# Modulated hybrid layer: recurrent heads, convolution branch and gated feed-forward network

A Trainium2 kernel in Tile, and a series of changes to it. Each change is traced through the code, then its result is given.

The kernel computes one layer on a 2048 by 512 activation: normalised input projections, a recurrent branch and a convolution branch, an output projection with a gated residual, and a gated feed-forward network. Weights stream from DRAM, `split` turns each block into a high and a low part, and `products` sums three matmuls per weight tile in PSUM. Feed-forward row tiles 4 to 43 use block sums from `make_u` in `pair_products`, and the down projection runs in four chunks of 11 tiles that alternate between two slot groups in `place`. Every operation is a node of `Program` that names what it reads and writes; `P.schedule()` gives the order in which the nodes are issued. On-chip buffers are tiles in named slots with `bufs=1`, so each new tile of a slot needs the release of the one before.

## The inputs

The reference program's inputs, by name, type and shape:

~~~text
x_prompt: float32 [1, 256, 2048]
x_sample: float32 [1, 256, 2048]
c_prompt: float32 [1, 2048]
c_sample: float32 [1, 2048]
w_ada: float32 [1, 2048, 12288]
b_ada: float32 [1, 12288]
norm1_g: float32 [1, 2048]
w_in: float32 [1, 2048, 6496]
mu_shift: float32 [1, 3424]
w0_decay: float32 [1, 2, 1024]
w2_decay: float32 [1, 2, 64, 1024]
a0: float32 [1, 1024]
a2: float32 [1, 64, 1024]
g2_gate: float32 [1, 160, 1024]
k_k: float32 [1, 1024]
k_a: float32 [1, 1024]
r_k: float32 [1, 16, 64]
lnx_g: float32 [1, 1024]
lnx_b: float32 [1, 1024]
conv_w: float32 [1, 3, 1024]
w_out: float32 [1, 2048, 2048]
norm2_g: float32 [1, 2048]
w_ffn_gate: float32 [1, 2048, 5632]
w_ffn_up: float32 [1, 2048, 5632]
w_ffn_down: float32 [1, 5632, 2048]
norm_f_g: float32 [2048]
~~~

## The kernel

This version passes the check below. Parts that the changes do not touch are left out, as marked.

~~~python
from collections import defaultdict
from contextlib import ExitStack
import heapq
import numpy as np
import concourse.bass as bass
import concourse.tile as tile
from concourse import mybir
from concourse._compat import with_exitstack
F32 = mybir.dt.float32
F32R = mybir.dt.float32r
AF = mybir.ActivationFunctionType
ALU = mybir.AluOpType
D = 2048
KT = D // 128
T = 512
TQ = 256
RW = 1024
NPAIR = 8
DFF = 5632
FT = DFF // 128
NCH = 4
FCH = FT // NCH
RMS_EPS = 1e-6
LNX_EPS = 64e-5
KAPPA = float(np.exp(-0.5))
G0 = 7
CLOCK_WINDOW, COLD, HOT = 3.413333, 0.4, 0.75
WINDOW, LEAST = 3.8, 0.45
LOOK, LOOK_PRIO = 0.15, 8
LAST_OUT, LAST_DOWN, FIRST_FFN = 4, 4, 4
ADA0 = ((0, 1), (1, 1)) + tuple((k, 2) for k in range(2, 14, 2)) + ((14, 1), (15, 1))
ADA_AT = ((0, 1, 2), (3, 4), (5,), (6,), (7,), (8,), (), ())
ADA_PE, ADA_LATE = (9, 10, 11), (12, 13, 14, 15)
P_MU, P_W0F, P_W0B, P_A0, P_KK, P_KA, P_RK, P_LG, P_LB = 0, 27, 35, 43, 51, 59, 67, 75, 83
P_CONV, P_N1, P_N2, P_NF, P_BADA, P_C = 91, 115, 131, 147, 163, 259
NP = 291
C_ID, C_STR, C_INC, C_I32, C_TWO, C_ONE, C_SEL, C_EVEN, C_ODD, C_UNIT, C_LO = (
    0, 128, 192, 256, 288, 352, 353, 355, 356, 357, 389)
NC = 391
class Slot:
    of = {}
    def __init__(self, name, pool, cols):
        self.name, self.pool, self.cols = name, pool, cols
        self.acc = []
        Slot.of[name] = self
        self.cur = self.base = None
        self.psum = name[0] == "b" and name[1:].isdigit()
class VT:
    def __init__(self, slot, dtype=F32, name=None):
        self.slot, self.dtype, self.name = slot, dtype, name or slot.name
        self.t = None
    def ap(self):
        if self.t is None:
            s = self.slot
            self.t = s.pool.tile([128, s.cols], self.dtype, tag=s.name, name=self.name, bufs=1)
        return self.t
    def v(self):
        return V(self, 0, 128, np.arange(self.slot.cols), ())
# ... lines 59 to 93 left out
    def __init__(self, vt, p0, p1, idx, ops):
        self.vt, self.p0, self.p1, self.idx, self.ops = vt, p0, p1, idx, ops
    def __getitem__(self, key):
        if not isinstance(key, tuple):
            key = (key,)
        a, b, _ = key[0].indices(self.p1 - self.p0)
        idx = self.idx[key[1:]] if len(key) > 1 else self.idx
        return V(self.vt, self.p0 + a, self.p0 + b, idx, self.ops + (("get", key),))
    def rearrange(self, pat, **kw):
        return V(self.vt, self.p0, self.p1, _rearr(self.idx, pat, kw), self.ops + (("rearrange", pat, kw),))
    def to_broadcast(self, shape):
        return V(self.vt, self.p0, self.p1, np.broadcast_to(self.idx, shape[1:]), self.ops + (("bc", shape),))
    def bitcast(self, dt):
        return V(self.vt, self.p0, self.p1, self.idx, self.ops + (("bit", dt),))
# ... lines 108 to 119 left out
    def region(self):
        bits = np.zeros(self.vt.slot.cols, np.uint8)
        bits[self.idx.ravel()] = 1
        return self.vt, self.p0, self.p1, int.from_bytes(np.packbits(bits).tobytes(), "big")
class Scratch:
    def __init__(self, t):
        self.t, self.slot = t, Slot("dram", None, 1)
        self.slot.cur = self
    def view(self, fn, r0=0, r1=1):
        return ScratchView(self, fn, r0, r1)
class ScratchView:
    def __init__(self, s, fn, r0, r1):
        self.s, self.fn, self.r0, self.r1 = s, fn, r0, r1
    def ap(self):
        return self.fn(self.s.t)
    def region(self):
        return self.s, self.r0, self.r1, 1
def R(x):
    return x.ap() if isinstance(x, (V, ScratchView)) else x
class Program:
    SAME = {"pe": 0.0, "act": 0.145, "dve": 0.13, "pool": 0.12, "sp": 0.0}
    @classmethod
    def latency(cls, a, b):
        if a == b:
            return cls.SAME[a]
        return 0.18 if b == "pe" else 0.2 if a == "pe" else 0.13
    def __init__(self):
        self.nodes = []
        self.hold = None
# ... lines 149 to 276 left out
TABLES = {AF.Exp: ("exp",), AF.Tanh: ("sig", "exp", "silu"), AF.Sigmoid: ("sig",), AF.Silu: ("silu",),
          AF.Sqrt: ("sqrt",)}
@with_exitstack
def hymba_layer_kernel(ctx: ExitStack, tc: tile.TileContext, xT, par, cst, w_ada0, w_ada1, w_in0, w_in1,
                       w_lora, w_out, w_gu0, w_gu1, w_down, yT):
    nc = tc.nc
    P = Program()
    add = P.add
    def pe(mms, prio, after=()):
        def price(m):
            cols, n = m[1].idx.size, m[3]
            if m[6]:
                return n / 2400.0 + 0.0133
            if cols > 64:
                return 0.124 if m[1].p1 - m[1].p0 <= 64 else max(0.218, n / 597.0)
            if cols > 32:
                return max(0.081, 0.0277 + n / 1200.0)
            return max(0.037, 0.0205 + n / 2400.0, min(0.056, 0.03 + n / 2400.0))
        cost = sum(price(m) for m in mms)
        rows = sum((1 if m[6] else 4) * m[3] / 2400.0 * (m[1].p1 - m[1].p0) * m[1].idx.size
                   for m in mms) / (16384 * cost)
        def fn():
            return [nc.tensor.matmul(R(out), lhsT=R(l), rhs=R(r), start=start, stop=stop)
                    for out, l, r, n, start, stop, one in mms]
        add("pe", cost, fn, [m[1] for m in mms] + [m[2] for m in mms] + list(after), [m[0] for m in mms], prio,
            table=mms[0][6],
            rows=rows)
    def mm(out, l, r, n, start=True, stop=True):
        return (out, l, r, n, start, stop, False)
    def tr(items, prio):
        def fn():
            return [nc.tensor.transpose(R(out), R(i), R(idn)) for out, i, idn in items]
        add("pe", (0.003 + items[0][0].idx.size / 1200.0) * len(items), fn,
            [i[1] for i in items] + [items[0][2]], [i[0] for i in items], prio)
    def held(out):
        return 0.1 * (out.p1 - out.p0 < 128)
    def act(out, in_, func, n, prio, scale=1.0, bias=0.0):
        ex = [x for x in (scale, bias) if isinstance(x, V)]
        add("act", (0.05 if in_.vt.slot.psum else 0.095) + n / 1200.0 + 0.09 * len(ex) + held(out),
            lambda: nc.scalar.activation(out=R(out), in_=R(in_), func=func, scale=R(scale), bias=R(bias)),
            [in_] + ex, [out], prio, table=TABLES.get(func))
    def acopy(out, in_, n, prio, scale=1.0):
        act(out, in_, AF.Copy, n, prio, scale=scale)
    def tt(out, a, b, op, n, prio, eng="dve"):
        e = nc.vector if eng == "dve" else nc.gpsimd
        add(eng, 0.07 + n / 960.0 + held(out) if eng == "dve" else 0.1 + n / 445.0,
            lambda: e.tensor_tensor(out=R(out), in0=R(a), in1=R(b), op=op), [a, b], [out], prio)
    def stt(out, a, s, b, op0, op1, n, prio, eng="dve"):
        e = nc.vector if eng == "dve" else nc.gpsimd
        add(eng, 0.07 + n / 960.0 + 0.06 * isinstance(s, V) if eng == "dve" else 0.1 + n / 720.0,
            lambda: e.scalar_tensor_tensor(out=R(out), in0=R(a), scalar=R(s), in1=R(b), op0=op0, op1=op1),
            [a, b, s], [out], prio)
    def ts(out, a, s1, op0, n, prio, s2=None, op1=None, fast=True, eng="dve"):
        e = nc.vector if eng == "dve" else nc.gpsimd
        def fn():
            if s2 is None:
                return e.tensor_scalar(out=R(out), in0=R(a), scalar1=R(s1), scalar2=None, op0=op0)
            return e.tensor_scalar(out=R(out), in0=R(a), scalar1=R(s1), scalar2=R(s2), op0=op0, op1=op1)
        cost = 0.07 + n / (1920.0 if fast else 960.0) if eng == "dve" else 0.1 + n * 0.0036
        cost += 0.06 * (isinstance(s1, V) + isinstance(s2, V)) + held(out)
        add(eng, cost, fn, [a, s1, s2], [out], prio)
    def recip(out, a, n, prio):
        add("dve", (0.08 if n < 64 else -0.06) + n / 120.0,
            lambda: nc.vector.reciprocal(out=R(out), in_=R(a)), [a], [out], prio)
    def scan(out, m, x, prio):
        add("dve", 1.13, lambda: nc.vector.tensor_tensor_scan(
            out=R(out), data0=R(m), data1=R(x), initial=0.0, op0=ALU.mult, op1=ALU.add), [m, x], [out], prio)
    def pset(out, val, n, prio):
        add("pool", 0.1 + n * 0.001, lambda: nc.gpsimd.memset(R(out), val), [], [out], prio)
    def dma(out, in_, nbytes, prio, eng="sp", after=()):
        e = nc.sync if eng == "sp" else nc.gpsimd
        cost = (0.65 if prio in (S_PRE, S_FIN) else 0.45) if eng == "sp" else 1.04
        add(eng, cost, lambda: e.dma_start(R(out), R(in_)), [in_, *after], [out], prio, nbytes=nbytes)
    def tr32(out, in_, n, prio):
        add("dve", 0.37 if n == 256 else 0.05 + n / 560.0, lambda: nc.vector.transpose(R(out), R(in_)), [in_], [out], prio)
    S_SPLIT, S_EVAC, S_CORE, S_FIN, S_PRE, S_MISC, S_ADA, S_MAIN = 0, 1, 2, 3, 4, 5, 8, 9
    S_HEAD, S_REV = 2, S_CORE
    cp = ctx.enter_context(tc.tile_pool(name="const", bufs=1))
    gp = ctx.enter_context(tc.tile_pool(name="arena", bufs=1))
    pp = ctx.enter_context(tc.tile_pool(name="banks", bufs=1, space=bass.MemoryType.PSUM))
    drp = ctx.enter_context(tc.tile_pool(name="dram", bufs=1, space=bass.MemoryType.DRAM))
    def const(name, cols, dt=F32):
        return VT(Slot(name, cp, cols), dt).v()
# ... lines 360 to 391 left out
    two = [cs[:, C_TWO + 32 * j:C_TWO + 32 * j + 32] for j in range(2)]
    ones = cs[:, C_ONE:C_ONE + 1]
    unit = cs[:, C_UNIT:C_UNIT + 32]
    selq = cs[:, C_SEL:C_SEL + 2]
    def pcol(base, i):
        return pm[:, base + i:base + i + 1]
    def fwd(v):
        return v.rearrange("p (q t) -> p q t", q=2)
    def rev(v):
        return fwd(v)[:, :, ::-1]
    wcount = {"raw": 0, "hl": 0, "ada": 0}
    ada_ring = [g[i] for i in (13, 14, 15, 18, 19, 20)]
    def split(src, n, keep=None):
        h = hl[wcount["hl"] % len(hl)]
        if keep:
            h = keep.pop(0)
        else:
            wcount["hl"] += 1
        hi, lo = h[:, 0:n], h[:, 512:512 + n]
        acopy(hi, src, n, S_SPLIT)
        tt(lo, src, hi.bitcast(F32), ALU.subtract, n, S_SPLIT)
        return hi, lo
    def load(src, prio=S_EVAC, kind="raw", nbytes=1 << 19, cols=1024):
        ring = raw0 if kind == "raw" else ada_ring
        t = ring[wcount[kind] % len(ring)][:, 0:cols]
        wcount[kind] += 1
        dma(t, src, nbytes, prio)
        return t
    def products(hi, lo, ah, al, ps, first, last, done):
        n = ah.idx.size
        pe([(ps, hi, ah, n, first, False, True), (ps, hi, al, n, False, False, True),
            (ps, lo, ah, n, False, last, True)], S_MAIN)
        if done is not None:
            done()
    def stream(blocks, tiles, upto=None, at=None, prio=S_EVAC, keep=None):
        at = at if at is not None else {"i": 0}
        while at["i"] < (len(tiles) if upto is None else upto):
            i = at["i"]
            if i % 8 == 0:
                at["raw"] = load(blocks(i // 8), prio)
            if i % 4 == 0:
                c = 128 * (i % 8)
                at["hl"] = split(at["raw"][:, c:c + 512], 512, keep)
            w = slice(128 * (i % 4), 128 * (i % 4) + 128)
            products(at["hl"][0][:, w], at["hl"][1][:, w], *tiles[i])
            at["i"] += 1
    bctr = {"n": 0}
    def next_bank(n=2):
        bctr["n"] += 1
        return bank[bctr["n"] % n]
    def mtile(acts, ps, done, t0=0, t1=T):
        n = len(acts)
        return [(acts[k][:, t0:t1], acts[k][:, T + t0:T + t1], ps, k == 0, k == n - 1,
                 (lambda: done(ps)) if k == n - 1 else None) for k in range(n)]
    def rms(sqacc, ps, psb, out, rs, prio, w0=0, w1=4):
        n = w1 - w0
        pe([mm(ps[:, w:w + 1], sqacc[:, 128 * w:128 * w + 128], ones, 1) for w in range(w0, w1)], prio)
        var, r, t = (rs[:, 4 * i + w0:4 * i + w1] for i in range(3))
        ts(var, ps[:, w0:w1], RMS_EPS, ALU.add, n, prio, fast=False)
        act(r, var, AF.Sqrt, n, prio)
        recip(r, r, n, prio)
        newton(r, var, t, n, prio)
        pe([mm(psb[:, 128 * w:128 * w + 128], r[:, w - w0:w - w0 + 1].to_broadcast([128, 128]), ident, 128)
            for w in range(w0, w1)], prio)
        if out is not None:
            acopy(out, psb, T, prio)
    def newton(r, var, t, n, prio):
        tt(t, r, r, ALU.mult, n, prio)
        tt(t, t, var, ALU.mult, n, prio)
        ts(t, t, -0.5, ALU.mult, n, prio, 1.5, ALU.add)
        tt(r, r, t, ALU.mult, n, prio)
    def sumsq(x, tmp, acc, first, prio):
        n = x.idx.size
        if first:
            act(acc, x, AF.Square, n, prio)
        else:
            act(tmp, x, AF.Square, n, prio)
            tt(acc, acc, tmp, ALU.add, n, prio)
    dma(cs, cst, 512 * NC, S_SPLIT)
    dma(pm, par, 148992, S_SPLIT)
    pset(e_rms, RMS_EPS, 1, S_SPLIT)
    pset(e_lnx, LNX_EPS, 1, S_SPLIT)
    pset(cmask, 1.0, T, S_MISC)
    pset(cmask[:, ::64], 0.0, 8, S_MISC)
    cin = pm[:, P_C:P_C + 32].rearrange("p (k q) -> p k q", q=2)
    act(sil, cin, AF.Silu, 32, S_SPLIT)
    def spread_sil():
        pset(sil32, 0.0, 512, S_SPLIT)
        acopy(sil32[:, :, 0:2], sil, 32, S_SPLIT)
    spread_sil()
    mu = pm[:, P_MU:P_MU + 27]
    ts(mue, mu, cs[:, C_EVEN:C_EVEN + 1], ALU.mult, 27, S_MISC)
    ts(muo, mu, cs[:, C_ODD:C_ODD + 1], ALU.mult, 27, S_MISC)
    ts(omu, mu, -1.0, ALU.mult, 27, S_MISC, 1.0, ALU.add)
    ts(oka, pm[:, P_KA:P_KA + 8], -1.0, ALU.mult, 8, S_MISC, 1.0, ALU.add)
    ts(ba1[:, 0:16], pm[:, P_BADA + 16:P_BADA + 32], 1.0, ALU.add, 16, S_MISC)
    ts(ba1[:, 16:32], pm[:, P_BADA + 64:P_BADA + 80], 1.0, ALU.add, 16, S_MISC)
    hn = [VT(s, F32R).v() for s in r1s]
    xt = [g[k // 2][:, T * (k % 2):T * (k % 2) + T] for k in range(KT)]
    rst, sqa = g[8][:, 0:T], g[8][:, T:2 * T]
    accs = [bank[i] for i in (0, 1, 2, 3, 4, 5, 7)]
    def ada_mm(ps, ws, k0, prio):
        n = ws[0].idx.size
        pe([mm(ps[32 * i:32 * i + 32, 0:n], sil32[:, k0 + i, :], w, n, k0 == 0, k0 + 4 == KT)
            for i, w in enumerate(ws)], prio)
    def ada_sum(ps, ar, pt, n, prio):
        acopy(ar, ps[:, 0:n], n, prio)
        pe([mm(pt[32 * e:32 * e + 32, 2 * j:2 * j + 2], ar[:, 128 * j + 32 * e:128 * j + 32 * e + 32], selq, 2,
               j == 0, j == n // 128 - 1) for j in range(n // 128) for e in range(4)], prio)
    def ada_blocks(k0, nk):
        n = 256 * nk
        for kk in range(0, KT, 4):
            b = 4 * k0 + kk // 4 * nk
            t = [load(w_ada0[b + i], S_CORE, "ada") for i in range(nk)]
            ada_mm(bank[6], [t[i * nk // 4][:, n * (i % (4 // nk)):n * (i % (4 // nk)) + n] for i in range(4)],
                   kk, S_CORE)
    def ada_mod(k0, nk):
# ... lines 509 to 515 left out
        for k in range(k0, k0 + nk):
# ... lines 517 to 521 left out
            tt(hn[k][:, T:], f, hn[k][:, 0:T].bitcast(F32), ALU.subtract, T, S_EVAC)
    def head_tiles(acts, accs, done):
        n = len(accs)
        return [(acts[k][:, 0:T], acts[k][:, T:2 * T], accs[m], k == 0, k == len(acts) - 1,
                 (lambda m=m: done(m)) if k == len(acts) - 1 else None) for k in range(len(acts)) for m in range(n)]
    def load_x():
        for j in range(8):
            dma(g[j].rearrange("p (k t) -> p k t", k=2),
                xT[256 * j:256 * j + 256, :].rearrange("(k p) t -> p k t", p=128), 1 << 19, S_SPLIT)
        for k in range(KT):
            sumsq(xt[k], g[9][:, 512 * (k % 2):512 * (k % 2) + 512], sqa, k == 0, S_CORE)
        rms(sqa, bank[5], bank[5], rst, rs4, S_CORE)
        for k in range(KT):
            tt(xt[k], xt[k], rst, ALU.mult, T, S_CORE)
    def shift(ps, i, out, prio):
        act(out, ps, AF.Copy, T, prio, scale=omu[:, i:i + 1])
        o, p = fwd(out), fwd(ps)
        stt(o[:, :, 1:], p[:, :, :TQ - 1], mue[:, i:i + 1], o[:, :, 1:], ALU.mult, ALU.add, T, prio)
        stt(o[:, :, :TQ - 1], p[:, :, 1:], muo[:, i:i + 1], o[:, :, :TQ - 1], ALU.mult, ALU.add, T, prio)
# ... lines 541 to 543 left out
    def rkv_done(p, j):
        return lambda ps: shift(ps, 3 + 3 * p + j, rkv[j], S_EVAC)
# ... lines 546 to 550 left out
    def parts(out, x, rows, mask):
        o, x = out[0:rows], x[0:rows]
        acopy(o, x, T, S_EVAC)
        stt(o, o.bitcast(F32), cs[0:rows, C_LO + mask:C_LO + mask + 1], x, ALU.mult, ALU.add, T, S_EVAC)
    ycat = [Scratch(drp.tile([128, T], F32, name=f"yc{i}")) for i in range(16)]
    def all_of(s):
        return s.view(lambda t: t)
    cc, cz = g[22][:, 0:T], g[22][:, T:2 * T]
    def conv_c(ps):
        acopy(cc, ps, T, S_EVAC)
    def conv_x(ps):
        tt(cz, cc, ps, ALU.mult, T, S_EVAC)
    def conv_b(i):
        def f(ps):
            act(cc, cz, AF.Copy, T, S_EVAC, scale=pcol(P_CONV + 8, i))
            o, z = fwd(cc), fwd(cz)
            stt(o[:, :, 1:], z[:, :, :TQ - 1], pcol(P_CONV, i), o[:, :, 1:], ALU.mult, ALU.add, T, S_EVAC)
            stt(o[:, :, :TQ - 1], z[:, :, 1:], pcol(P_CONV + 16, i), o[:, :, :TQ - 1], ALU.mult, ALU.add, T, S_EVAC)
            tt(cc, cc, ps, ALU.mult, T, S_EVAC)
            dma(all_of(ycat[8 + i]), cc, 1 << 18, S_EVAC)
        return f
    def head_done(m):
        if m < 3:
            shift(accs[m], m, lr[m], S_EVAC)
            if m == 0:
                for h in range(2):
                    a, b = slice(64 * h, 64 * h + 64), slice(64 - 64 * h, 128 - 64 * h)
                    act(lt[h][a], lr[0][a], AF.Tanh, T, S_EVAC)
                    dma(lt[h][b], lt[h][a], 1 << 17, S_EVAC)
                    parts(lw[h], lt[h], 128, 0)
            elif m == 1:
                acopy(lt[2][0:64], lr[1][0:64], T, S_EVAC)
                dma(lt[2][64:128], lt[2][0:64], 1 << 17, S_EVAC)
                parts(lw[2], lt[2], 128, 0)
                act(lt[3][64:96], lr[1][64:96], AF.Sigmoid, T, S_EVAC)
                for i in range(2):
                    dma(lt[3][32 * i:32 * i + 32], lt[3][64:96], 1 << 16, S_EVAC)
                parts(lg[2], lt[3], 96, 1)
            else:
                act(lr[2], lr[2], AF.Sigmoid, T, S_EVAC)
                acopy(lg[0], lr[2], T, S_EVAC)
                tt(lg[1], lr[2], lg[0].bitcast(F32), ALU.subtract, T, S_EVAC)
        elif m < 6:
            rkv_done(0, m - 3)(accs[m])
        else:
            conv_c(accs[m])
    head, at = head_tiles(hn, accs, head_done), {"i": 0}
    for i, (k0, nk) in enumerate(ADA0):
        ada_blocks(k0, nk)
        if i == 0:
            load_x()
        else:
            stream(lambda i: w_in0[i], head, G0 * ADA0[i - 1][0], at, S_HEAD)
        ada_mod(k0, nk)
    stream(lambda i: w_in0[i], head, at=at, prio=S_HEAD)
    def ada_rest(gi, slots=None, prio=S_ADA):
        ps = bank[5 if slots is None else 6]
        if slots is not None:
            ws = [VT(s).v()[:, 0:1024] for s in slots]
            for b, w in enumerate(ws):
                dma(w, w_ada1[gi, b], 1 << 19, S_ADA)
            for b in range(0, KT // 2, 2):
                ada_mm(ps, [ws[b + i // 2][:, 512 * (i % 2):512 * (i % 2) + 512] for i in range(4)], 2 * b, prio)
            ada_sum(ps, tmp(), ps, T, S_MISC)
        else:
            for kk in range(KT):
                w = wide["aw"][:, 512 * (kk % 2):512 * (kk % 2) + 512]
                dma(w, w_ada1[gi, kk // 2, :, 512 * (kk % 2):512 * (kk % 2) + 512], 1 << 18, S_ADA,
                    after=[hn[KT - 1]] if gi == 0 and kk < 2 else [])
                for q in range(2):
                    c = wide["aacc"][:, T * q:T * q + T]
                    if kk == 0:
                        ts(c, w, sil[:, kk, q:q + 1], ALU.mult, T, S_ADA)
                    else:
                        stt(c, w, sil[:, kk, q:q + 1], c, ALU.mult, ALU.add, T, S_ADA)
            a = wide["aacc"].rearrange("p (q j e i) -> p e q j i", q=2, j=4, e=4)
            pe([mm(ps[32 * e:32 * e + 32, 128 * q:128 * q + 128], unit, a[:, e, q], 128)
                for q in range(2) for e in range(4)], S_MISC)
            tr32(asum, ps[:, 0:256], 256, S_MISC)
        kind, k0 = 2 + gi // 4, 4 * (gi % 4)
        m = ps[:, 0:8].rearrange("p (j q) -> p j q", q=2)
        if slots is None:
            m = asum.rearrange("p (q j i) -> p j q i", q=2, j=4)[:, :, :, 0]
        o = md[:, kind, k0:k0 + 4, :]
        c = ba1[:, 16 + k0:20 + k0] if kind == 4 else pm[:, P_BADA + 16 * kind + k0:P_BADA + 16 * kind + k0 + 4]
        tt(o, m, c[:, :, None].to_broadcast([128, 4, 2]), ALU.add, 8, S_MISC)
        if kind == 4:
            tt(o, o, pm[:, P_N2 + k0:P_N2 + k0 + 4][:, :, None].to_broadcast([128, 4, 2]), ALU.mult, 8, S_MISC)
    H = [slice(0, 64), slice(64, 128)]
    SLOT_B, SLOT_K = (0, 1), (1, 0)
    LQ = [[g[2 * h + d][:, 0:512].rearrange("p (c x) -> p c x", c=8) for d in range(2)] for h in range(2)]
    LR = [[g[2 * h + d][:, 512:1024].rearrange("p (c x) -> p c x", c=8) for d in range(2)] for h in range(2)]
    FE = [g[6 + d].rearrange("p (a c x) -> p a c x", a=2, c=8) for d in range(2)]
    KEY = [g[8 + d].rearrange("p (c h x) -> p c h x", c=8, h=2) for d in range(2)]
    XZ = g[12][:, 0:1024].rearrange("p (u x) -> p u x", u=16)
    X, Z = XZ[:, :, 0:32], XZ[:, :, 32:64]
    BK = [g[8 + d].rearrange("p (c s t) -> p c s t", c=8, s=2) for d in range(2)]
    SV = [g[10 + h].rearrange("p (d c x) -> p d c x", d=2, c=8) for h in range(2)]
    E = [g[14][:, 520 * d:520 * d + 520].rearrange("p (c t) -> p c t", c=8) for d in range(2)]
    UI = g[12][:, 0:1024].rearrange("p (s t) -> p s t", s=32)
    W = g[14][:, 0:512].rearrange("p (s t) -> p s t", s=32)
    AD = g[14][:, 512:1024].rearrange("p (u t) -> p u t", u=16)
    PZ = g[14][:, 512:1024].rearrange("p (u x) -> p u x", u=16)
    TM = g[15][:, 0:256]
    RHS = g[15][:, 0:256].rearrange("p (d q x) -> p d q x", d=2, q=2)
    S0 = g[15][:, 256:512].rearrange("p (d q x) -> p d q x", d=2, q=2)
    AO = g[15][:, 512:1024].rearrange("p (u t) -> p u t", u=16)
# ... lines 658 to 664 left out
    def cbank():
        cb["n"] += 1
        return bank[2 + cb["n"] % 3]
    def head_sums(ps, x, n, prio):
        m = 128 // n
        pe([mm(ps[32 * w:32 * w + 32, 0:n], two[j], x[:, 128 * w + n * j:128 * w + n * j + n], n, j == 0, j == m - 1)
            for j in range(m) for w in range(4)], prio)
    hrow = {n: Scratch(drp.tile([2, T], F32, name=f"hr{n}")) for n in ("pre", "bon", "mean", "var")}
    vrow, vrev = (Scratch(drp.tile([T, 128], F32, name=n)) for n in ("vrow", "vrev"))
    def spread(name, row, out, prio):
        for h in range(2):
            dma(hrow[name].view(lambda t, h=h: t[h:h + 1, :].rearrange("h (j t) -> (h j) t", t=row.idx.size), h, h + 1),
                row[h::row.idx.size // 4, :], 2048, prio)
        for h in range(2):
            dma(out[64 * h:64 * h + 64], hrow[name].view(lambda t, h=h: t[h:h + 1, :].to_broadcast([64, T]), h, h + 1),
                1 << 17, prio)
    def low_rank(p):
# ... lines 682 to 717 left out
    def core(p):
        A = S_CORE
# ... lines 720 to 726 left out
        def values(d, h, a, b, c):
            def src(t):
                t = t.rearrange("(c r) f -> r c f", r=64)[:, :, 64 * h:64 * h + 64]
                return t[:, c - b + a + 1:c + 1][:, ::-1] if d else t[:, c:c + b - a]
            dma(SV[h][H[1 - h], d, a:b, :], (vrow, vrev)[d].view(src), (b - a) << 14, S_REV)
# ... lines 732 to 802 left out
        F, S = [slice(64 * h, 64 * h + 32) for h in range(2)], [slice(64 * h + 32, 64 * h + 64) for h in range(2)]
# ... lines 804 to 812 left out
        DQ = [(d, q) for d in range(2) for q in range(2)]
        for n in range(4):
            def sv(h, d, q):
                return SV[h][:, d, (4 * q + n - 1) % 8 if h == 0 else 4 * q + n, :]
            def y_out(h, d, q):
                t0 = 256 * q + 64 * (3 - n if d else n)
                return yb[H[h], t0:t0 + 64]
# ... lines 820 to 878 left out
    def w_in_tiles(done):
        b0 = wb["n"]
        wb["n"] += 2
        stream(lambda i: w_in1[b0 + i], mtile(hn, next_bank(), done))
# ... lines 883 to 886 left out
    def load_y(i, dst, prio):
        y = dst[:, T:].bitcast(F32)
        if i != NPAIR - 1:
            dma(y, all_of(ycat[i]), 1 << 18, prio)
        else:
            y = y0
        acopy(dst[:, 0:T], y, T, prio)
        tt(dst[:, T:], y, dst[:, 0:T].bitcast(F32), ALU.subtract, T, prio)
    def gated_add(kind, m):
        def f(ps):
            for q in range(2):
                s = slice(TQ * q, TQ * q + TQ)
                stt(x1[m][:, s], ps[:, s], md[:, kind, m, q:q + 1], x1[m][:, s], ALU.mult, ALU.add, TQ, S_EVAC)
        return f
    def gated_half(kind, m, q):
        def f(ps):
            s = slice(TQ * q, TQ * q + TQ)
            stt(x1[m][:, s], ps, md[:, kind, m, q:q + 1], x1[m][:, s], ALU.mult, ALU.add, TQ, S_EVAC)
            sumsq(x1[m][:, s], tmp()[:, s], sqa2[:, s], False, S_EVAC)
        return f
    def halves(blocks, acts, done, tiles, last, slots, norm, at):
        kept = [VT(x, F32R).v() for x in slots]
        for q in range(2):
            part = []
            for m in range(KT - last, KT):
                part += mtile(acts, next_bank(5)[:, 0:TQ], done(m, q), TQ * q, TQ * q + TQ)
            if q == 0:
                stream(blocks, tiles, at=at)
                stream(blocks, tiles + part, at=at, keep=list(kept))
            else:
                for i, t in enumerate(part):
                    w = 128 * (i % 4)
                    products(kept[i // 4][:, w:w + 128], kept[i // 4][:, 512 + w:640 + w], *t)
            norm(q, slice(TQ * q, TQ * q + TQ))
# ... lines 921 to 923 left out
    for p in range(NPAIR):
# ... lines 925 to 927 left out
        else:
            for i in range(8):
                load_y(8 + i, yc[i], S_EVAC)
            for m in range(KT):
                dma(x1[m], xT[128 * m:128 * m + 128, :], 1 << 18, S_EVAC)
            tiles = []
            for m in range(KT):
                tiles += mtile(yc, next_bank(), gated_add(2, m))
            stream(lambda i: w_out[0, i], tiles)
        P.hold = len(P.nodes) - 1 if p else None
        for gi in ADA_AT[p]:
            ada_rest(gi)
# ... lines 940 to 947 left out
    tq = {"n": 0}
    def tmp():
        tq["n"] += 1
        return tmpq[tq["n"] % len(tmpq)]
    accs2 = [bank[i] for i in (0, 1, 2, 3, 4, 6)]
    rst2, sqa2 = bank[7], g[23][:, T:2 * T]
    for i in range(8):
        load_y(i, yr[i], S_EVAC)
    def out_done(m):
        def f(ps):
            gated_add(2, m)(ps)
            save_x1(m)
            sumsq(x1[m], tmp(), sqa2, m == 0, S_EVAC)
        return f
    def out_half(m, q):
        def f(ps):
            gated_half(2, m, q)(ps)
            if q:
                save_x1(m)
        return f
    tiles = head_tiles(yr, accs2, lambda m: out_done(m)(accs2[m]))
    for m in range(len(accs2), KT - LAST_OUT):
        tiles += mtile(yr, next_bank(5), out_done(m))
    hn2 = [VT(s, F32R).v() for s in r1s[0:8] + gs[0:8]]
    rstq = [bank[7], bank[5]]
    def hn2_half(k, q):
        t, s = tmp(), slice(TQ * q, TQ * q + TQ)
        stt(t[:, s], x1[k][:, s], md[:, 4, k, q:q + 1], rstq[q][:, s], ALU.mult, ALU.mult, TQ, S_EVAC)
        act(hn2[k][:, s], t[:, s], AF.Identity, TQ, S_EVAC, bias=md[:, 3, k, q:q + 1])
        stt(hn2[k][:, T + TQ * q:T + TQ * q + TQ], t[:, s], md[:, 3, k, q:q + 1], hn2[k][:, s].bitcast(F32),
            ALU.add, ALU.subtract, TQ, S_EVAC)
        act(x1[k][:, s], t[:, s], AF.Identity, TQ, S_EVAC, bias=md[:, 3, k, q:q + 1])
    def norm2(q, s):
        rms(sqa2, rstq[q], rstq[q], None, rs4, S_SPLIT, 2 * q, 2 * q + 2)
        for k in range(FIRST_FFN):
            hn2_half(k, q)
    x1d = [Scratch(drp.tile([128, T], F32, name=f"x1d{m}")) for m in range(KT)]
    def save_x1(m):
        dma(all_of(x1d[m]), x1[m], 1 << 18, S_EVAC)
    at = {"i": 0}
    stream(lambda i: w_out[1, i], tiles, 8 * len(accs2), at)
    spread_sil()
    for gi, slots in zip(ADA_PE, (gs[8:16], r1s[0:8], gs[8:16])):
        ada_rest(gi, slots)
    halves(lambda i: w_out[1, i], yr, out_half, tiles, LAST_OUT, gs[8:16], norm2, at)
    for k in range(FIRST_FFN, KT):
        for q in range(2):
            hn2_half(k, q)
    ua = [VT(s, F32R).v()[:, 0:2 * T] for s in gs[18:20] + r1s[8:14]]
    ub = [VT(s, F32R).v()[:, 0:2 * T] for s in gs[8:16]]
    def rows_of(j):
        return 4 * (j // 2) + j % 2, 4 * (j // 2) + j % 2 + 2
    def make_u(j):
        x, y = (x1[k] for k in rows_of(j))
        b11, b12, b21, b22 = x[:, 0:TQ], x[:, TQ:T], y[:, 0:TQ], y[:, TQ:T]
        tt(b11, b12, b11, ALU.subtract, TQ, S_MISC)
        tt(b12, b22, b12, ALU.add, TQ, S_MISC)
        tt(b22, b22, b11, ALU.add, TQ, S_MISC)
        tt(b21, b21, b22, ALU.subtract, TQ, S_MISC)
        for u, v in ((ua[j], x), (ub[j], y)):
            acopy(u[:, 0:T], v, T, S_MISC)
            tt(u[:, T:], v, u[:, 0:T].bitcast(F32), ALU.subtract, T, S_MISC)
    actd = [Scratch(drp.tile([128, T], F32, name=f"act{f}")) for f in range(FT)]
    sg = {}
    def gate_done(f_):
        def f(ps):
            sg[f_] = tmp()
            act(sg[f_], ps, AF.Silu, T, S_EVAC)
        return f
    def up_done(f_):
        def f(ps):
            t = sg.pop(f_)
            tt(t, t, ps, ALU.mult, T, S_EVAC)
            dma(all_of(actd[f_]), t, 1 << 18, S_EVAC)
        return f
    def head2_done(m):
        (gate_done if m < 3 else up_done)(m % 3)(accs2[m])
    tiles, at = head_tiles(hn2, accs2, head2_done), {"i": 0}
    n0 = FIRST_FFN * len(accs2)
    kept = [VT(x, F32R).v() for x in gs[16:20] + [Slot.of[n] for n in ("aw", "aacc")]]
    for q in range(2):
        s = slice(TQ * q, TQ * q + TQ)
        part = [(ah[:, s], al[:, s], ps[:, s], first and q == 0, last, done)
                for ah, al, ps, first, last, done in tiles[:n0]]
        if q == 0:
            stream(lambda i: w_gu0[i], part, at=at, keep=list(kept))
# ... lines 1034 to 1040 left out
    for j in range(2):
        stream(lambda i, j=j: w_gu1[2 * j + i], mtile(hn2, bank[j], (gate_done, up_done)[j](3)))
    def ring(slots, dt=F32R):
        v, n = [VT(s, dt).v() for s in slots], [0]
        def take():
            n[0] += 1
            return v[(n[0] - 1) % len(v)]
        return take
# ... lines 1049 to 1052 left out
    def pair_weights(f, j, n):
# ... lines 1054 to 1060 left out
        tt(y[:, 0:512].rearrange("p (a c) -> p a c", a=2), x[:, 0:256][:, None, :].to_broadcast(two256),
           x[:, 256:768].rearrange("p (a c) -> p a c", a=2), ALU.subtract, 512, S_SPLIT)
        tt(y[:, 512:768], x[:, 512:768], y[:, 0:256], ALU.subtract, 256, S_SPLIT)
        tt(y[:, 768:1024], x[:, 768:1024], y[:, 512:768], ALU.subtract, 256, S_SPLIT)
        acopy(hs, y, 1024, S_SPLIT)
        tt(la[:, 0:768], x[:, 256:1024], ha[:, 0:768].bitcast(F32), ALU.subtract, 768, S_SPLIT)
        tt(ls, y, hs.bitcast(F32), ALU.subtract, 1024, S_SPLIT)
        def part(h, l, c):
            return h[:, c:c + 128], l[:, c:c + 128]
        return [([part(ha, la, c + 128 * i) for c in (256, 512, 0)],
                 [part(hs, ls, c + 128 * i) for c in (0, 512, 256, 768)]) for i in range(2)]
    def half(t, i):
        return t[:, TQ * i:TQ * i + TQ], t[:, T + TQ * i:T + TQ * i + TQ]
    def pair_products(f, j, banks):
        place = [[(0, 0, 0), (0, 1, 1), (1, 1, 0)], [(3, 0, 1), (2, 0, 0), (2, 1, 1), (1, 0, 1)]]
        seen = {}
        for n in range(KT // 4):
            ws = pair_weights(f, j, n)
            for g_ in range(2):
                for i in range(2):
                    k = 2 * n + i
                    x, y = (hn2[r] for r in rows_of(k))
                    xs = [[half(x, 0), half(y, 0), half(ub[k], 0)],
                          [half(ua[k], 0), half(ub[k], 1), half(ua[k], 1), half(y, 1)]][g_]
                    for (hi, lo), (ah, al), (b, c, end) in zip(ws[i][g_], xs, place[g_]):
                        ps, stop = banks[b][:, TQ * c:TQ * c + TQ], bool(end) and k == KT // 2 - 1
                        pe([(ps, hi, ah, TQ, k == 0 and b not in seen, False, True),
                            (ps, hi, al, TQ, False, False, True), (ps, lo, ah, TQ, False, stop, True)], S_MAIN,
                           after=[seen[b]] if k == 0 and b in seen else [])
                        seen.setdefault(b, ps)
    def pair_sums(banks, out):
        s_ = sums2
        t1, t2, p1 = s_[:, 0:TQ], s_[:, TQ:T], s_[:, T:T + TQ]
        p2, p5, p6, p7 = (banks[b][:, TQ * c:TQ * c + TQ] for b, c in ((0, 1), (3, 0), (2, 0), (2, 1)))
        acopy(p1, banks[0][:, 0:TQ], TQ, S_EVAC)
        tt(t1, p1, p6, ALU.add, TQ, S_EVAC)
        tt(out[:, 0:TQ], p1, p2, ALU.add, TQ, S_EVAC)
        tt(t2, t1, p7, ALU.add, TQ, S_EVAC)
        tt(out[:, 3 * TQ:], t2, p5, ALU.add, TQ, S_EVAC)
        tt(t1, t1, p5, ALU.add, TQ, S_EVAC)
        tt(out[:, TQ:3 * TQ], s_[:, 0:T], banks[1], ALU.add, T, S_EVAC)
    for f in range(4, FT, 2):
        pair_products(f, 0, bank[4:8])
        pair_sums(bank[4:8], gate2)
        act(gate2, gate2, AF.Silu, 2 * T, S_EVAC)
        pair_products(f, 1, bank[0:4])
        pair_sums(bank[0:4], up2)
        tt(up2, up2, gate2, ALU.mult, 2 * T, S_EVAC)
        for i in range(2):
            dma(all_of(actd[f + i]), up2[:, T * i:T * i + T], 1 << 18, S_EVAC)
    by_pair = [s for j in range(KT // 2)
               for s in [v.vt.slot for v in (hn2[rows_of(j)[0]], hn2[rows_of(j)[1]], ua[j], ub[j])]]
    place = [by_pair[0:FCH], by_pair[FCH:2 * FCH]]
    sums = [VT(s).v() for s in by_pair[2 * FCH:2 * FCH + 8]]
    x1 = [sums[m // 2][:, T * (m % 2):T * (m % 2) + T] for m in range(KT)]
    def halves_of(slots):
        return [t[:, T * i:T * i + T] for t in (VT(s).v() for s in slots) for i in range(2)]
    early = halves_of([Slot.of[n] for n in ("aw", "aacc")])
    in_act, in_x1 = halves_of(r1s[14:16] + gs[16:17]), halves_of(gs[17:18] + by_pair[2 * FCH + 8:])
    hl[:] = [VT(s, F32R).v() for s in hls]
    raw0[:] = [VT(s).v() for s in raws]
    tmpv = [VT(gs[i]).v() for i in (20, 21, 22)]
    tmpq[:] = [tmpv[i // 2][:, T * (i % 2):T * (i % 2) + T] for i in range(6)]
    sqa2 = VT(gs[23]).v()[:, T:]
    bctr["n"] = 3
    def load_act(c, i, after=()):
        a = VT(place[c % 2][i], F32R).v()[:, 0:2 * T]
        t = early.pop(0) if early else in_act[(FCH * c + i) % len(in_act)]
        dma(t, all_of(actd[FCH * c + i]), 1 << 18, S_EVAC, after=after)
        acopy(a[:, 0:T], t, T, S_EVAC)
        tt(a[:, T:], t, a[:, 0:T].bitcast(F32), ALU.subtract, T, S_EVAC)
        return a
    def load_x1(m, after=()):
        if m < KT:
            dma(in_x1[m % len(in_x1)], all_of(x1d[m]), 1 << 18, S_EVAC, after=after)
    def add_x1(m, q0, q1):
        xt = in_x1[m % len(in_x1)]
        for q in range(q0, q1):
            s = slice(TQ * q, TQ * q + TQ)
            stt(x1[m][:, s], x1[m][:, s], md[:, 5, m, q:q + 1], xt[:, s], ALU.mult, ALU.add, TQ, S_EVAC)
    AHEAD = 3
    def down_done(c, m):
        def f(ps):
            if c == 0:
                acopy(x1[m], ps, T, S_EVAC)
            else:
                tt(x1[m], x1[m], ps, ALU.add, T, S_EVAC)
            if c == NCH - 1:
                add_x1(m, 0, 2)
                sumsq(x1[m], tmp(), sqa2, m == 0, S_EVAC)
                load_x1(m + AHEAD, [x1[m]])
            elif m < FCH:
                coming.append(load_act(c + 1, m, [x1[m]]))
            elif c == NCH - 2 and m >= KT - AHEAD:
                load_x1(m - (KT - AHEAD), [x1[m]])
        return f
    def down_half(m, q):
        def f(ps):
            s = slice(TQ * q, TQ * q + TQ)
            tt(x1[m][:, s], x1[m][:, s], ps, ALU.add, TQ, S_EVAC)
            add_x1(m, q, q + 1)
            sumsq(x1[m][:, s], tmp()[:, s], sqa2[:, s], False, S_EVAC)
            if q == 0:
                load_x1(m + AHEAD, [x1[m][:, s]])
        return f
    acts = [load_act(0, i) for i in range(FCH)]
    wide.update((n, VT(Slot.of[n]).v()) for n in ("aw", "aacc"))
    for c in range(NCH):
        tiles, last, coming = [], LAST_DOWN * (c + 1 == NCH), []
        for m in range(KT - last):
            tiles += mtile(acts, next_bank(5), down_done(c, m))
        if not last:
            stream(lambda i, c=c: w_down[c, i], tiles)
            acts = coming
        if c == 0:
            for gi in ADA_LATE:
                ada_rest(gi)
    def norm_f(q, s):
        b = bank[7 - q]
        rms(sqa2, b, b, None, rs4, S_SPLIT, 2 * q, 2 * q + 2)
        for m in range(0, KT, 2):
            o = fwd(tmp())
            for j in range(2):
                stt(o[:, j], x1[m + j][:, s], pcol(P_NF, m + j), b[:, s], ALU.mult, ALU.mult, TQ, S_EVAC)
            dma(yT[128 * m:128 * m + 256, s].rearrange("(k p) t -> p k t", p=128), o, 1 << 18, S_EVAC)
    halves(lambda i: w_down[NCH - 1, i], acts, down_half, tiles, LAST_DOWN, place[0], norm_f, {"i": 0})
    order = P.schedule()
    with tc.manual_schedule():
        for i in order:
            P.nodes[i][2]()
def _cols(v):
    return np.ascontiguousarray(np.asarray(v).reshape(-1, 128).T)
def _blocks(tiles):
    n = tiles.shape[0]
    return np.ascontiguousarray(tiles.reshape(n // 8, 8, 128, 128).transpose(0, 2, 1, 3)).reshape(n // 8, 128, 1024)
def _mtiles(w):
    k, m = w.shape
    return w.reshape(k // 128, 128, m // 128, 128).transpose(2, 0, 1, 3).reshape(-1, 128, 128)
def _ktiles(w):
    k, m = w.shape
    return w.reshape(k // 128, 128, m // 128, 128).transpose(0, 2, 1, 3).reshape(-1, 128, 128)
def _consts():
    c = np.zeros((128, NC), np.float32)
    p, s = np.arange(128), np.arange(128) % 64
    t = np.arange(64)
# ... lines 1206 to 1218 left out
def _layout(inp):
# ... lines 1220 to 1228 left out
    par = np.zeros((128, NP), np.float32)
    for i, c in enumerate(mcols):
        par[:len(c), P_MU + i] = mu[c]
    par[:, P_W0F:P_W0F + 8] = _cols(a["w0_decay"][0, 0])
    par[:, P_W0B:P_W0B + 8] = _cols(a["w0_decay"][0, 1])
# ... lines 1234 to 1283 left out
_INS = ["xT", "par", "cst", "w_ada0", "w_ada1", "w_in0", "w_in1", "w_lora", "w_out", "w_gu0", "w_gu1", "w_down"]
def kernel(**inputs):
# ... lines 1286 to 1290 left out
    for name in _INS:
        arrays[f"in_{name}_dram"] = lay[name]
        args.append(nc.dram_tensor(f"in_{name}_dram", lay[name].shape, F32, kind="ExternalInput").ap())
    yT = nc.dram_tensor("out_yT_dram", (D, T), F32, kind="ExternalOutput").ap()
# ... lines 1295 to 1300 left out
~~~

## The check

Each version is built for the chip and then run in the instruction-level simulator with its race detector on. The run must end, and the outputs must be finite and agree with the reference within bounds. A version can fail by a data race (a PSUM bank conflict among them), a semaphore race, a deadlock, NaN or inf, wrong values, a read of memory that it has not written, or a refusal by the build. The simulator fills memory that was never written with NaN and refuses most reads of bytes that still belong to an earlier tile. Tile gives a tile its slot at its first write; tiles of one tag take their slots in the order in which the code first writes them, while other ready work may be reordered; a deadlock over slots is found when the kernel is built.

## Change 1, to the kernel above

~~~diff
--- before.py
+++ after.py
@@ -1113,46 +1113,41 @@
     place = [by_pair[0:FCH], by_pair[FCH:2 * FCH]]
     sums = [VT(s).v() for s in by_pair[2 * FCH:2 * FCH + 8]]
     x1 = [sums[m // 2][:, T * (m % 2):T * (m % 2) + T] for m in range(KT)]
-    def halves_of(slots):
-        return [t[:, T * i:T * i + T] for t in (VT(s).v() for s in slots) for i in range(2)]
-    early = halves_of([Slot.of[n] for n in ("aw", "aacc")])
-    in_act, in_x1 = halves_of(r1s[14:16] + gs[16:17]), halves_of(gs[17:18] + by_pair[2 * FCH + 8:])
+    in_act, in_x1 = ([t[:, T * i:T * i + T] for t in (VT(s).v() for s in slots) for i in range(2)]
+                     for slots in (r1s[14:16] + gs[16:17], gs[17:18] + by_pair[2 * FCH + 8:]))
     hl[:] = [VT(s, F32R).v() for s in hls]
     raw0[:] = [VT(s).v() for s in raws]
     tmpv = [VT(gs[i]).v() for i in (20, 21, 22)]
     tmpq[:] = [tmpv[i // 2][:, T * (i % 2):T * (i % 2) + T] for i in range(6)]
     sqa2 = VT(gs[23]).v()[:, T:]
+    wide.update((n, VT(Slot.of[n]).v()) for n in ("aw", "aacc"))
     bctr["n"] = 3
-    def load_act(c, i, after=()):
-        a = VT(place[c % 2][i], F32R).v()[:, 0:2 * T]
-        t = early.pop(0) if early else in_act[(FCH * c + i) % len(in_act)]
-        dma(t, all_of(actd[FCH * c + i]), 1 << 18, S_EVAC, after=after)
-        acopy(a[:, 0:T], t, T, S_EVAC)
-        tt(a[:, T:], t, a[:, 0:T].bitcast(F32), ALU.subtract, T, S_EVAC)
-        return a
-    def load_x1(m, after=()):
-        if m < KT:
-            dma(in_x1[m % len(in_x1)], all_of(x1d[m]), 1 << 18, S_EVAC, after=after)
+    def load_acts(c):
+        acts = []
+        for i, s in enumerate(place[c % 2]):
+            a = VT(s, F32R).v()[:, 0:2 * T]
+            t = in_act[(FCH * c + i) % len(in_act)]
+            dma(t, all_of(actd[FCH * c + i]), 1 << 18, S_EVAC)
+            acopy(a[:, 0:T], t, T, S_EVAC)
+            tt(a[:, T:], t, a[:, 0:T].bitcast(F32), ALU.subtract, T, S_EVAC)
+            acts.append(a)
+        return acts
     def add_x1(m, q0, q1):
         xt = in_x1[m % len(in_x1)]
+        if q0 == 0:
+            dma(xt, all_of(x1d[m]), 1 << 18, S_EVAC)
         for q in range(q0, q1):
             s = slice(TQ * q, TQ * q + TQ)
             stt(x1[m][:, s], x1[m][:, s], md[:, 5, m, q:q + 1], xt[:, s], ALU.mult, ALU.add, TQ, S_EVAC)
-    AHEAD = 3
     def down_done(c, m):
         def f(ps):
             if c == 0:
                 acopy(x1[m], ps, T, S_EVAC)
-            else:
-                tt(x1[m], x1[m], ps, ALU.add, T, S_EVAC)
+                return
+            tt(x1[m], x1[m], ps, ALU.add, T, S_EVAC)
             if c == NCH - 1:
                 add_x1(m, 0, 2)
                 sumsq(x1[m], tmp(), sqa2, m == 0, S_EVAC)
-                load_x1(m + AHEAD, [x1[m]])
-            elif m < FCH:
-                coming.append(load_act(c + 1, m, [x1[m]]))
-            elif c == NCH - 2 and m >= KT - AHEAD:
-                load_x1(m - (KT - AHEAD), [x1[m]])
         return f
     def down_half(m, q):
         def f(ps):
@@ -1160,13 +1155,11 @@
             tt(x1[m][:, s], x1[m][:, s], ps, ALU.add, TQ, S_EVAC)
             add_x1(m, q, q + 1)
             sumsq(x1[m][:, s], tmp()[:, s], sqa2[:, s], False, S_EVAC)
-            if q == 0:
-                load_x1(m + AHEAD, [x1[m][:, s]])
         return f
-    acts = [load_act(0, i) for i in range(FCH)]
-    wide.update((n, VT(Slot.of[n]).v()) for n in ("aw", "aacc"))
+    acts = load_acts(0)
     for c in range(NCH):
-        tiles, last, coming = [], LAST_DOWN * (c + 1 == NCH), []
+        coming = load_acts(c + 1) if c + 1 < NCH else None
+        tiles, last = [], LAST_DOWN * (c + 1 == NCH)
         for m in range(KT - last):
             tiles += mtile(acts, next_bank(5), down_done(c, m))
         if not last:
~~~

This change replaces the per-tile `load_act` and `load_x1` prefetches with `load_acts`, which loads a whole chunk before its predecessor's products, and moves the `x1d` load into `add_x1`. Two things are to be checked: whether every earlier reader of a `place[c % 2]` slot precedes its new tile in `load_acts`, and whether each `in_x1` half holds tile `m` for both calls of `add_x1`.

At pass `c`, `coming = load_acts(c + 1) if c + 1 < NCH else None` makes 11 tiles in `place[(c + 1) % 2]`. For chunks 2 and 3 the former tiles there are the acts of chunk `c - 1`. Their last readers are the products of `stream(lambda i, c=c: w_down[c, i], tiles)`, written one pass earlier. For chunks 0 and 1 the former tiles belong to `hn2`, `ua` and `ub`, last read by `pair_products`, whose loop ends before. Chunk `c` itself reads the other 11 slots. No new tile's first write therefore stands ahead of a read of the tile it replaces.

`add_x1` loads `x1d[m]` only under `if q0 == 0:`. For m = 0 to 11 `down_done` calls `add_x1(m, 0, 2)`, so one load serves both adds on the spot. For m = 12 to 15 `down_half` calls it with q = 0 for all four tiles, then with q = 1 and no load. Modulo the six halves these tiles take halves 0, 1, 2 and 3. They are distinct and no load follows tile 15, so each half still holds tile `m` at its second call.

Verdict: it passes the check.

Result: the version passed the check.

## Change 2, to the kernel above

~~~diff
--- before.py
+++ after.py
@@ -443,9 +443,13 @@
         n = len(acts)
         return [(acts[k][:, t0:t1], acts[k][:, T + t0:T + t1], ps, k == 0, k == n - 1,
                  (lambda: done(ps)) if k == n - 1 else None) for k in range(n)]
-    def rms(sqacc, ps, psb, out, rs, prio, w0=0, w1=4):
+    def rms(sqacc, ps, psb, out, rs, prio, w0=0, w1=4, more=None):
         n = w1 - w0
-        pe([mm(ps[:, w:w + 1], sqacc[:, 128 * w:128 * w + 128], ones, 1) for w in range(w0, w1)], prio)
+        for x in (sqacc, more):
+            if x is not None:
+                pe([mm(ps[:, w:w + 1], x[:, 128 * w:128 * w + 128], ones, 1,
+                       more is None or x is sqacc and w == w0, more is None or x is more and w + 1 == w1)
+                    for w in range(w0, w1)], prio)
         var, r, t = (rs[:, 4 * i + w0:4 * i + w1] for i in range(3))
         ts(var, ps[:, w0:w1], RMS_EPS, ALU.add, n, prio, fast=False)
         act(r, var, AF.Sqrt, n, prio)
@@ -618,12 +622,12 @@
                 dma(w, w_ada1[gi, kk // 2, :, 512 * (kk % 2):512 * (kk % 2) + 512], 1 << 18, S_ADA,
                     after=[hn[KT - 1]] if gi == 0 and kk < 2 else [])
                 for q in range(2):
-                    c = wide["aacc"][:, T * q:T * q + T]
+                    c = aacc[:, T * q:T * q + T]
                     if kk == 0:
                         ts(c, w, sil[:, kk, q:q + 1], ALU.mult, T, S_ADA)
                     else:
                         stt(c, w, sil[:, kk, q:q + 1], c, ALU.mult, ALU.add, T, S_ADA)
-            a = wide["aacc"].rearrange("p (q j e i) -> p e q j i", q=2, j=4, e=4)
+            a = aacc.rearrange("p (q j e i) -> p e q j i", q=2, j=4, e=4)
             pe([mm(ps[32 * e:32 * e + 32, 128 * q:128 * q + 128], unit, a[:, e, q], 128)
                 for q in range(2) for e in range(4)], S_MISC)
             tr32(asum, ps[:, 0:256], 256, S_MISC)
@@ -1121,7 +1125,8 @@
     raw0[:] = [VT(s).v() for s in raws]
     tmpv = [VT(gs[i]).v() for i in (20, 21, 22)]
     tmpq[:] = [tmpv[i // 2][:, T * (i % 2):T * (i % 2) + T] for i in range(6)]
-    sqa2 = VT(gs[23]).v()[:, T:]
+    squares = VT(gs[23]).v()
+    last_sq, sqa2 = squares[:, 0:T], squares[:, T:]
     bctr["n"] = 3
     def load_act(c, i, after=()):
         a = VT(place[c % 2][i], F32R).v()[:, 0:2 * T]
@@ -1133,35 +1138,36 @@
     def load_x1(m, after=()):
         if m < KT:
             dma(in_x1[m % len(in_x1)], all_of(x1d[m]), 1 << 18, S_EVAC, after=after)
-    def add_x1(m, q0, q1):
-        xt = in_x1[m % len(in_x1)]
-        for q in range(q0, q1):
-            s = slice(TQ * q, TQ * q + TQ)
-            stt(x1[m][:, s], x1[m][:, s], md[:, 5, m, q:q + 1], xt[:, s], ALU.mult, ALU.add, TQ, S_EVAC)
-    AHEAD = 3
+    AHEAD, tiles_done = 3, {}
     def down_done(c, m):
         def f(ps):
+            if c == NCH - 1:
+                gated_add(5, m)(ps)
+                sumsq(x1[m], tmp(), sqa2, m == 0, S_EVAC)
+                tiles_done.get(m, lambda: None)()
+                return
             if c == 0:
                 acopy(x1[m], ps, T, S_EVAC)
             else:
                 tt(x1[m], x1[m], ps, ALU.add, T, S_EVAC)
-            if c == NCH - 1:
-                add_x1(m, 0, 2)
-                sumsq(x1[m], tmp(), sqa2, m == 0, S_EVAC)
+            if m < FCH:
+                coming.append(load_act(c + 1, m, [x1[m]]))
+            if c == NCH - 2:
+                for q in range(2):
+                    s = slice(TQ * q, TQ * q + TQ)
+                    stt(x1[m][:, s], x1[m][:, s], md[:, 5, m, q:q + 1], in_x1[m % len(in_x1)][:, s], ALU.mult, ALU.add,
+                        TQ, S_MISC)
                 load_x1(m + AHEAD, [x1[m]])
-            elif m < FCH:
-                coming.append(load_act(c + 1, m, [x1[m]]))
-            elif c == NCH - 2 and m >= KT - AHEAD:
+            elif c == NCH - 3 and m >= KT - AHEAD:
                 load_x1(m - (KT - AHEAD), [x1[m]])
         return f
     def down_half(m, q):
+        if m + 1 < KT:
+            return gated_half(5, m, q)
         def f(ps):
             s = slice(TQ * q, TQ * q + TQ)
-            tt(x1[m][:, s], x1[m][:, s], ps, ALU.add, TQ, S_EVAC)
-            add_x1(m, q, q + 1)
-            sumsq(x1[m][:, s], tmp()[:, s], sqa2[:, s], False, S_EVAC)
-            if q == 0:
-                load_x1(m + AHEAD, [x1[m][:, s]])
+            stt(x1[m][:, s], ps, md[:, 5, m, q:q + 1], x1[m][:, s], ALU.mult, ALU.add, TQ, S_EVAC)
+            act(last_sq[:, s], x1[m][:, s], AF.Square, TQ, S_EVAC)
         return f
     acts = [load_act(0, i) for i in range(FCH)]
     wide.update((n, VT(Slot.of[n]).v()) for n in ("aw", "aacc"))
@@ -1175,13 +1181,21 @@
         if c == 0:
             for gi in ADA_LATE:
                 ada_rest(gi)
+    rs_sb, ON_POOL = in_act[0], (0, 4, 8)
+    for m in ON_POOL:
+        for j in range(2):
+            tiles_done[m + j] = lambda x=x1[m + j], m=m + j: acopy(x, x, T, S_MISC, scale=pcol(P_NF, m))
     def norm_f(q, s):
         b = bank[7 - q]
-        rms(sqa2, b, b, None, rs4, S_SPLIT, 2 * q, 2 * q + 2)
+        rms(sqa2, b, b, None, rs4, S_SPLIT, 2 * q, 2 * q + 2, last_sq)
+        acopy(rs_sb[:, s], b[:, s], TQ, S_EVAC)
         for m in range(0, KT, 2):
             o = fwd(tmp())
             for j in range(2):
-                stt(o[:, j], x1[m + j][:, s], pcol(P_NF, m + j), b[:, s], ALU.mult, ALU.mult, TQ, S_EVAC)
+                if m in ON_POOL:
+                    tt(o[:, j], x1[m + j][:, s], rs_sb[:, s], ALU.mult, TQ, S_EVAC, "pool")
+                else:
+                    stt(o[:, j], x1[m + j][:, s], pcol(P_NF, m + j), b[:, s], ALU.mult, ALU.mult, TQ, S_EVAC)
             dma(yT[128 * m:128 * m + 256, s].rearrange("(k p) t -> p k t", p=128), o, 1 << 18, S_EVAC)
     halves(lambda i: w_down[NCH - 1, i], acts, down_half, tiles, LAST_DOWN, place[0], norm_f, {"i": 0})
     order = P.schedule()
~~~

This change adds the residual a chunk earlier, gives the last tile's squares to `rms` as `last_sq`, moves some output products to the pool engine, and writes `aacc` for `wide["aacc"]` in `ada_rest`. Two things are to be checked: whether `aacc` names the tile owning its slot at every `ada_rest` call, and whether the start flags in `rms` make each column sum `sqacc` and `more`.

`VT.ap` makes its tile once, under `if self.t is None:`, with `bufs=1`. `wide.update(...)` replaces dictionary entries; no printed line rebinds the bare name `aacc`. The nine `ADA_AT` calls and the four `ADA_LATE` calls so share one tile, held until the last access of gi = 15.

Between them, the sixth entry of `kept` needs the slot `aacc`; `acopy(hi, src, n, S_SPLIT)` writes it first. It carries weight tiles 20 to 23. Tile 21 is k = 3, m = 3, so without it `accs2[3]` stays unfinished and `up_done(0)` cannot fill `actd[0]`. `early` loads `actd[0]` into the slot `aw`, and the later `wide["aw"]` waits for that slot. The late `ts(c, w, ...)` reads `wide["aw"]`. The holder's last accesses thus wait for the `kept` tile, which waits for the holder's single slot.

In `rms` with `more` given, only `sqacc`'s column `w0` starts. By the Trainium skill's "PSUM — Partial Sum Buffer" this clears the bank's bits, so the next column overwrites and `more` adds to both. That place holds; the slot circle stops the build.

Verdict: it deadlocks.

Result: the version deadlocked.

~~~text
DeadlockException: Deadlock detected!
Tile aacc_10061 (needed by I-10062, InstActivation from kernel.py::316) is waiting for a slot of tag 'aacc' (without tag= or offset=, a tile's tag is its name) of pool 'arena' (bufs=1); all of that tag's slots are held by aacc_1172.
If the tiles on a line above must be live at the same time, raise bufs= for their tag or give some of them another tag.
  line 1309, in kernel: with tile.TileContext(nc) as tc:
~~~

## Change 3, to the kernel above

~~~diff
--- before.py
+++ after.py
@@ -976,7 +976,6 @@
         act(hn2[k][:, s], t[:, s], AF.Identity, TQ, S_EVAC, bias=md[:, 3, k, q:q + 1])
         stt(hn2[k][:, T + TQ * q:T + TQ * q + TQ], t[:, s], md[:, 3, k, q:q + 1], hn2[k][:, s].bitcast(F32),
             ALU.add, ALU.subtract, TQ, S_EVAC)
-        act(x1[k][:, s], t[:, s], AF.Identity, TQ, S_EVAC, bias=md[:, 3, k, q:q + 1])
     def norm2(q, s):
         rms(sqa2, rstq[q], rstq[q], None, rs4, S_SPLIT, 2 * q, 2 * q + 2)
         for k in range(FIRST_FFN):
~~~

This change removes from `hn2_half` the activation that writes the scaled and shifted `t` back into `x1[k]`. Two things are to be checked: whether `x1[k]` holds the values that `make_u` must combine when it reads them, and whether `x1d`, written by `save_x1`, holds the residual that `load_x1` later brings back.

`make_u` takes `x, y = (x1[k] for k in rows_of(j))` and forms differences and sums of their 256-column blocks, which it splits into `ua[j]` and `ub[j]`. `pair_products` multiplies these beside halves of `hn2`, and `pair_sums` combines the seven products. That identity needs both operands to come from the same matrix. `hn2_half` still writes the scaled and shifted values to `hn2[k]`, but with the activation gone nothing printed puts them into `x1[k]`. The last writers of `x1[k]` before `make_u` are `gated_add` and `gated_half`, so it holds the residual before normalisation.

`x1d` is sound: `out_done` calls `save_x1(m)` after `gated_add`, and `out_half` calls it at q = 1, after both halves are added. `load_x1` brings back that residual.

In `pair_sums` only `out[:, 0:TQ]`, made of `p1` and `p2`, uses `hn2` alone. The other three quarters add `p5`, `p6` or `p7`, which are products of `ua` or `ub`. This holds for every pair from `range(4, FT, 2)`, so 40 of 44 gate and up tiles are wrong, and the down projection carries the error into both 256-column halves of `yT`.

Verdict: it gives wrong values.

Result: the version gave wrong values.

~~~text
output 0 (1, 256, 2048): relative error 1.106e+00 (under 2e-2 is asked for); farthest at (0, 192, 2019): -4541.4921875 for 806.57421875
output 1 (1, 256, 2048): relative error 1.193e+00 (under 2e-2 is asked for); farthest at (0, 79, 145): 3793.27783203125 for -1585.7501220703125
~~~

## Change 4, to the kernel above

~~~diff
--- before.py
+++ after.py
@@ -443,9 +443,13 @@
         n = len(acts)
         return [(acts[k][:, t0:t1], acts[k][:, T + t0:T + t1], ps, k == 0, k == n - 1,
                  (lambda: done(ps)) if k == n - 1 else None) for k in range(n)]
-    def rms(sqacc, ps, psb, out, rs, prio, w0=0, w1=4):
+    def rms(sqacc, ps, psb, out, rs, prio, w0=0, w1=4, more=None):
         n = w1 - w0
-        pe([mm(ps[:, w:w + 1], sqacc[:, 128 * w:128 * w + 128], ones, 1) for w in range(w0, w1)], prio)
+        for x in (sqacc, more):
+            if x is not None:
+                pe([mm(ps[:, w:w + 1], x[:, 128 * w:128 * w + 128], ones, 1,
+                       more is None or x is sqacc and w == w0, more is None or x is more and w + 1 == w1)
+                    for w in range(w0, w1)], prio)
         var, r, t = (rs[:, 4 * i + w0:4 * i + w1] for i in range(3))
         ts(var, ps[:, w0:w1], RMS_EPS, ALU.add, n, prio, fast=False)
         act(r, var, AF.Sqrt, n, prio)
@@ -1121,7 +1125,8 @@
     raw0[:] = [VT(s).v() for s in raws]
     tmpv = [VT(gs[i]).v() for i in (20, 21, 22)]
     tmpq[:] = [tmpv[i // 2][:, T * (i % 2):T * (i % 2) + T] for i in range(6)]
-    sqa2 = VT(gs[23]).v()[:, T:]
+    squares = VT(gs[23]).v()
+    last_sq, sqa2 = squares[:, 0:T], squares[:, T:]
     bctr["n"] = 3
     def load_act(c, i, after=()):
         a = VT(place[c % 2][i], F32R).v()[:, 0:2 * T]
@@ -1133,35 +1138,36 @@
     def load_x1(m, after=()):
         if m < KT:
             dma(in_x1[m % len(in_x1)], all_of(x1d[m]), 1 << 18, S_EVAC, after=after)
-    def add_x1(m, q0, q1):
-        xt = in_x1[m % len(in_x1)]
-        for q in range(q0, q1):
-            s = slice(TQ * q, TQ * q + TQ)
-            stt(x1[m][:, s], x1[m][:, s], md[:, 5, m, q:q + 1], xt[:, s], ALU.mult, ALU.add, TQ, S_EVAC)
-    AHEAD = 3
+    AHEAD, tiles_done = 3, {}
     def down_done(c, m):
         def f(ps):
+            if c == NCH - 1:
+                gated_add(5, m)(ps)
+                sumsq(x1[m], tmp(), sqa2, m == 0, S_EVAC)
+                tiles_done.get(m, lambda: None)()
+                return
             if c == 0:
                 acopy(x1[m], ps, T, S_EVAC)
             else:
                 tt(x1[m], x1[m], ps, ALU.add, T, S_EVAC)
-            if c == NCH - 1:
-                add_x1(m, 0, 2)
-                sumsq(x1[m], tmp(), sqa2, m == 0, S_EVAC)
+            if m < FCH:
+                coming.append(load_act(c + 1, m, [x1[m]]))
+            if c == NCH - 2:
+                for q in range(2):
+                    s = slice(TQ * q, TQ * q + TQ)
+                    stt(x1[m][:, s], x1[m][:, s], md[:, 5, m, q:q + 1], in_x1[m % len(in_x1)][:, s], ALU.mult, ALU.add,
+                        TQ, S_MISC)
                 load_x1(m + AHEAD, [x1[m]])
-            elif m < FCH:
-                coming.append(load_act(c + 1, m, [x1[m]]))
-            elif c == NCH - 2 and m >= KT - AHEAD:
+            elif c == NCH - 3 and m >= KT - AHEAD:
                 load_x1(m - (KT - AHEAD), [x1[m]])
         return f
     def down_half(m, q):
+        if m + 1 < KT:
+            return gated_half(5, m, q)
         def f(ps):
             s = slice(TQ * q, TQ * q + TQ)
-            tt(x1[m][:, s], x1[m][:, s], ps, ALU.add, TQ, S_EVAC)
-            add_x1(m, q, q + 1)
-            sumsq(x1[m][:, s], tmp()[:, s], sqa2[:, s], False, S_EVAC)
-            if q == 0:
-                load_x1(m + AHEAD, [x1[m][:, s]])
+            stt(x1[m][:, s], ps, md[:, 5, m, q:q + 1], x1[m][:, s], ALU.mult, ALU.add, TQ, S_EVAC)
+            act(last_sq[:, s], x1[m][:, s], AF.Square, TQ, S_EVAC)
         return f
     acts = [load_act(0, i) for i in range(FCH)]
     wide.update((n, VT(Slot.of[n]).v()) for n in ("aw", "aacc"))
@@ -1175,13 +1181,21 @@
         if c == 0:
             for gi in ADA_LATE:
                 ada_rest(gi)
+    rs_sb, ON_POOL = in_act[0], (0, 4, 8)
+    for m in ON_POOL:
+        for j in range(2):
+            tiles_done[m + j] = lambda x=x1[m + j], m=m + j: acopy(x, x, T, S_MISC, scale=pcol(P_NF, m))
     def norm_f(q, s):
         b = bank[7 - q]
-        rms(sqa2, b, b, None, rs4, S_SPLIT, 2 * q, 2 * q + 2)
+        rms(sqa2, b, b, None, rs4, S_SPLIT, 2 * q, 2 * q + 2, last_sq)
+        acopy(rs_sb[:, s], b[:, s], TQ, S_EVAC)
         for m in range(0, KT, 2):
             o = fwd(tmp())
             for j in range(2):
-                stt(o[:, j], x1[m + j][:, s], pcol(P_NF, m + j), b[:, s], ALU.mult, ALU.mult, TQ, S_EVAC)
+                if m in ON_POOL:
+                    tt(o[:, j], x1[m + j][:, s], rs_sb[:, s], ALU.mult, TQ, S_EVAC, "pool")
+                else:
+                    stt(o[:, j], x1[m + j][:, s], pcol(P_NF, m + j), b[:, s], ALU.mult, ALU.mult, TQ, S_EVAC)
             dma(yT[128 * m:128 * m + 256, s].rearrange("(k p) t -> p k t", p=128), o, 1 << 18, S_EVAC)
     halves(lambda i: w_down[NCH - 1, i], acts, down_half, tiles, LAST_DOWN, place[0], norm_f, {"i": 0})
     order = P.schedule()
~~~

This change adds the residual into `x1` one chunk earlier, passes the last tile's squares to `rms` as `last_sq`, and moves some output products in `norm_f` to the pool engine. Two things are to be checked: whether the start flags in `rms` make each column sum `sqacc` and `more`, and whether each `in_x1` half is loaded before its residual add and reloaded only after it.

With `more` given, `rms` starts only where `x is sqacc and w == w0`; the matmuls for `more` write the same two columns without a start. The Trainium skill's "PSUM — Partial Sum Buffer" says a start clears the written bits of the whole bank on the 32-partition quadrants that the matmul writes, and a matmul without it overwrites where the bit is clear and adds where it is set. So `sqacc` starts column `w0`, overwrites column `w0 + 1`, and `more` adds to both. `last_sq[:, s]` is written at m = 15 of the same q, and its 256 columns are those that `rms` reads.

`load_x1` fills halves 0, 1 and 2 with tiles 0 to 2 at c = 1, m = 13 to 15. At c = 2, step `m` adds half `m % 6` and then loads tile `m + 3`, up to 15. From m = 3 on, the half it reloads last held tile `m - 3`, added three steps before; for m = 0 to 2 the half held no tile yet. `ADA_LATE` fills `md[:, 5]` after chunk 0.

The pool products read `rs_sb`, an SBUF copy, and `x1` tiles scaled by `pcol(P_NF, m)` after their squares were taken, so the output product is the same.

Verdict: it passes the check.

Result: the version passed the check.
